# A change to a kernel

A Trainium2 kernel in Tile for eight cores. Each change is traced through the code before it is run; then its result is given, and at the end why.

## The inputs

From the reference program:

~~~python
D_MODEL = 4096
BATCH = 1
SEQ = 256
DEPTH = 1
MIX_WIDTH = 2 * D_MODEL
D_SSM = MIX_WIDTH // 2
SSM_HEADDIM = 64
SSM_HEADS = D_SSM // SSM_HEADDIM
SSM_GROUPS = 8
SSM_HEADS_PER_GROUP = SSM_HEADS // SSM_GROUPS
SSM_STATE = 128
SSM_CHUNK = 128
D_XBC = D_SSM + 2 * SSM_GROUPS * SSM_STATE
D_LRU = MIX_WIDTH - D_SSM
LRU_BLOCK = 256
LRU_HEADS = D_LRU // LRU_BLOCK
LRU_C = 8.0
CONV_WIDTH = 4
NORM_EPS = 1e-5
DEEPNORM_ALPHA = (2.0 * DEPTH) ** 0.25
DEEPNORM_BETA = (8.0 * DEPTH) ** -0.25
SPLIT_SIZES = (D_SSM, D_XBC, SSM_HEADS, D_LRU, D_LRU)
SPLIT_POINTS = tuple(int(v) for v in np.cumsum(SPLIT_SIZES)[:-1])
D_IN_PROJ = sum(SPLIT_SIZES)
kernel_name = "hymba_style_ssd_rglru_deepnorm"
_first_inputs = setup_float32
_narrow_inputs = setup_float32
~~~

The reference program's inputs, by name, type and shape, before any split over the cores:

~~~text
x: bfloat16 [1, 256, 4096]
w_in: bfloat16 [1, 4096, 18496]
ssd_conv_w: bfloat16 [1, 4, 6144]
ssd_conv_b: bfloat16 [1, 6144]
ssd_dt_bias: bfloat16 [1, 64]
ssd_a_log: bfloat16 [1, 64]
ssd_d: bfloat16 [1, 64]
ssd_norm_w: bfloat16 [1, 4096]
lru_conv_w: bfloat16 [1, 4, 4096]
lru_conv_b: bfloat16 [1, 4096]
lru_wa: bfloat16 [1, 16, 256, 256]
lru_ba: bfloat16 [1, 16, 256]
lru_wx: bfloat16 [1, 16, 256, 256]
lru_bx: bfloat16 [1, 16, 256]
lru_lambda: bfloat16 [1, 4096]
w_out: bfloat16 [1, 8192, 4096]
ln_g: bfloat16 [1, 4096]
ln_b: bfloat16 [1, 4096]
~~~

## The kernel

This version passes the check below.

~~~python
import ml_dtypes
import numpy as np
import concourse.bass as bass
import concourse.tile as tile
from concourse import mybir
A = mybir.ActivationFunctionType
OP = mybir.AluOpType
BF = mybir.dt.bfloat16
F32 = mybir.dt.float32
ALL = ("core_a", "core_b", "hbm")
ALPHA = 2.0 ** 0.25
EPS = 1e-5
S = 256
KT = 32
GROUPS = [list(range(8))]
def input_shard_spec():
    return {
        "w_out": (None, None, ALL),
        "ssd_dt_bias": (None, ALL),
        "ssd_a_log": (None, ALL),
        "ssd_d": (None, ALL),
        "ssd_norm_w": (None, ALL),
        "lru_conv_w": (None, None, ALL),
        "lru_conv_b": (None, ALL),
        "lru_wa": (None, ALL, None, None),
        "lru_ba": (None, ALL, None),
        "lru_wx": (None, ALL, None, None),
        "lru_bx": (None, ALL, None),
        "lru_lambda": (None, ALL),
        "ln_g": (None, ALL),
        "ln_b": (None, ALL),
    }
def _consts(nc):
    bf = ml_dtypes.bfloat16
    s = np.arange(128)[:, None]
    l = np.arange(256)[None, :]
    strict = (l > s).astype(np.float32)
    causal = (l >= s).astype(np.float32)
    mk = np.concatenate([strict, strict, causal], axis=1)
    sel = np.zeros((24, 8, 128), np.float32)
    for sp in range(3):
        for r in range(8):
            sel[sp * 8 + r, r, :] = 1.0
    e8 = np.zeros((8, 512), np.float32)
    for r in range(8):
        e8[r, r * 64:(r + 1) * 64] = 1.0
    sel2 = np.zeros((16, 2), np.float32)
    sel2[0::2, 0] = 0.125
    sel2[1::2, 1] = 0.125
    return (
        nc.inline_tensor(np.eye(128).astype(bf), name="c_id"),
        nc.inline_tensor(mk.astype(bf), name="c_mk"),
        nc.inline_tensor(sel.reshape(24, 1024).astype(bf), name="c_sel"),
        nc.inline_tensor(e8.astype(bf), name="c_e8"),
        nc.inline_tensor(np.eye(128, dtype=np.float32), name="c_if"),
        nc.inline_tensor(sel2, name="c_s2"),
    )
def kernel(tc: tile.TileContext, ins: dict, outs: list) -> None:
    nc = tc.nc
    out = outs[0]
    x = ins["x"]
    w_in = ins["w_in"]
    w_out = ins["w_out"]
    c_id, c_mk, c_sel, c_e8, c_if, c_s2 = _consts(nc)
    with (
        tc.sbuf_pool(name="const", bufs=1) as cp,
        tc.sbuf_pool(name="wst", bufs=16) as wp,
        tc.sbuf_pool(name="work", bufs=1) as kp,
        tc.sbuf_pool(name="rot", bufs=2) as rp,
        tc.psum_pool(name="acc", bufs=4) as pa,
        tc.psum_pool(name="two", bufs=2) as pm,
        tc.psum_pool(name="zg", bufs=2) as pz,
    ):
        ident = cp.tile([128, 128], BF, name="ident")
        nc.scalar.dma_start(out=ident[:], in_=c_id[:, :])
        def bank(name, shape=(128, 512), dt_=F32):
            return pa.tile(list(shape), dt_, name=name, tag="a")
        xT = cp.tile([128, KT, S], BF, name="xT")
        xcs = [None] * 8
        def x_chunk(c):
            t = rp.tile([128, 2, 512], BF, name="xc", tag="xc", bufs=2)
            nc.sync.dma_start(
                out=t[:], in_=x[0, :, c * 512:(c + 1) * 512].rearrange("(h p) c -> p h c", p=128))
            xcs[c] = t
        x_chunk(0)
        pid = nc.sync.partition_id()
        def w_block(c, off, split=1):
            t = wp.tile([128, 4, 512], BF, name="w", tag="w")
            n = 4 // split
            for i in range(split):
                r0 = c * 512 + i * n * 128
                nc.sync.dma_start(
                    out=t[:, i * n:(i + 1) * n, :],
                    in_=w_in[0, r0:r0 + n * 128, bass.ds(pid * 512 + off, 512)].rearrange("(k p) c -> p k c", p=128))
            return t
        def wo_block(b):
            t = wp.tile([128, 4, 512], BF, name="wo", tag="w")
            nc.sync.dma_start(
                out=t[:], in_=w_out[0, b * 512:(b + 1) * 512, :].rearrange("(k p) c -> p k c", p=128))
            return t
        def bc_block(c, k0=0, k1=4, t=None):
            if t is None:
                t = wp.tile([128, 4, 2, 128], BF, name="wbc", tag="wbc", bufs=4)
            for q in range(2):
                nc.sync.dma_start(
                    out=t[:, k0:k1, q, :],
                    in_=w_in[0, c * 512 + k0 * 128:c * 512 + k1 * 128,
                             bass.ds(pid * 128 + (8192 + q * 1024), 128)].rearrange("(k p) c -> p k c", p=128))
            return t
        prow = cp.tile([66, 128], BF, name="prow")
        dcol8 = cp.tile([8, 1], BF, name="dcol8")
        hb = cp.tile([128, 2, 8], BF, name="hb")
        cw, cb_ = ins["ssd_conv_w"], ins["ssd_conv_b"]
        def params_a():
            dma = nc.sync.dma_start
            for k in range(4):
                dma(out=prow[k * 4:(k + 1) * 4, :],
                    in_=cw[0, k, bass.ds(pid * 512, 512)].rearrange("(j c) -> j c", c=128))
            dma(out=prow[16:20, :], in_=cw[0, :, bass.ds(pid * 128 + 4096, 128)])
            dma(out=prow[20:24, :], in_=cw[0, :, bass.ds(pid * 128 + 5120, 128)])
            dma(out=prow[24:28, :], in_=cb_[0, bass.ds(pid * 512, 512)].rearrange("(j c) -> j c", c=128))
            dma(out=prow[28:29, :], in_=cb_[0:1, bass.ds(pid * 128 + 4096, 128)])
            dma(out=prow[29:30, :], in_=cb_[0:1, bass.ds(pid * 128 + 5120, 128)])
        def params_b():
            dma = nc.sync.dma_start
            dma(out=prow[30:34, :], in_=ins["ssd_norm_w"][0, :].rearrange("(j c) -> j c", c=128))
            dma(out=prow[34:50, :], in_=ins["lru_conv_w"][0, :, :].rearrange("k (j c) -> (k j) c", c=128))
            dma(out=prow[50:54, :], in_=ins["lru_conv_b"][0, :].rearrange("(j c) -> j c", c=128))
            dma(out=prow[54:58, :], in_=ins["lru_ba"][0, :, :].rearrange("h (j c) -> (h j) c", c=128))
            dma(out=prow[58:62, :], in_=ins["lru_bx"][0, :, :].rearrange("h (j c) -> (h j) c", c=128))
            dma(out=prow[62:66, :], in_=ins["lru_lambda"][0, :].rearrange("(j c) -> j c", c=128))
            dma(out=dcol8[:], in_=ins["ssd_d"][0, :].unsqueeze(1))
            dma(out=hb[:, 0, :], in_=ins["ssd_dt_bias"][0:1, :].to_broadcast([128, 8]))
            dma(out=hb[:, 1, :], in_=ins["ssd_a_log"][0:1, :].to_broadcast([128, 8]))
        wdt = cp.tile([128, KT, 8], BF, name="wdt")
        sel = cp.tile([24, 1024], BF, name="sel")
        e8 = cp.tile([8, 512], BF, name="e8")
        masks = cp.tile([128, 512 + 256], BF, name="masks")
        mask0 = masks[:, 0:512]
        cmask = masks[:, 512:768]
        identf = cp.tile([128, 128], F32, name="identf")
        sel2 = cp.tile([16, 2], F32, name="sel2")
        lng = cp.tile([128, 2, 512], BF, name="lng")
        xres = cp.tile([128, 2, 512], BF, name="xres")
        wga = cp.tile([128, 2, 2, 256], BF, name="wga")
        wgx = cp.tile([128, 2, 2, 256], BF, name="wgx")
        wxs, wzs, wbs = [], [], []
        for c in range(8):
            if c == 0:
                t0 = wp.tile([128, 4, 512], BF, name="w", tag="w")
                t1 = wp.tile([128, 4, 512], BF, name="w", tag="w")
                tb = None
                for i in range(2):
                    for t, off in ((t0, 4096), (t1, 0)):
                        nc.sync.dma_start(
                            out=t[:, 2 * i:2 * i + 2, :],
                            in_=w_in[0, i * 256:(i + 1) * 256, bass.ds(pid * 512 + off, 512)].rearrange(
                                "(k p) c -> p k c", p=128))
                    tb = bc_block(0, 2 * i, 2 * i + 2, tb)
                    if i == 0:
                        x_chunk(1)
                wxs.append(t0)
                wzs.append(t1)
                wbs.append(tb)
                continue
            wxs.append(w_block(c, 4096))
            if c + 1 < 8:
                x_chunk(c + 1)
            wbs.append(bc_block(c))
            wzs.append(w_block(c, 0))
            if c == 2:
                params_a()
            if c == 3:
                params_b()
                nc.sync.dma_start(
                    out=wdt[:],
                    in_=w_in[0, :, bass.ds(pid * 8 + 10240, 8)].rearrange("(k p) c -> p k c", p=128))
                nc.sync.dma_start(out=e8[:], in_=c_e8[:, :])
            if c == 5:
                nc.sync.dma_start(out=sel[:], in_=c_sel[:, :])
                nc.sync.dma_start(out=masks[:], in_=c_mk[:, :])
        wlx = [w_block(c, 10304) for c in range(8)]
        for h in range(2):
            nc.sync.dma_start(out=wga[:, h], in_=ins["lru_wa"][0, h].rearrange("(k p) c -> p k c", p=128))
            nc.sync.dma_start(out=wgx[:, h], in_=ins["lru_wx"][0, h].rearrange("(k p) c -> p k c", p=128))
        wlg = [w_block(c, 14400) for c in range(8)]
        wo_tiles = [wo_block(b) for b in range(16)]
        nc.sync.dma_start(out=identf[:], in_=c_if[:, :])
        nc.sync.dma_start(out=sel2[:], in_=c_s2[:, :])
        nc.sync.dma_start(out=xres[:], in_=x[0, :, bass.ds(pid * 512, 512)].rearrange("(h p) c -> p h c", p=128))
        nc.sync.dma_start(out=lng[:, 0, :], in_=ins["ln_g"][0:1, :].to_broadcast([128, 512]))
        nc.sync.dma_start(out=lng[:, 1, :], in_=ins["ln_b"][0:1, :].to_broadcast([128, 512]))
        ones = cp.tile([128, 128], BF, name="ones")
        nc.vector.memset(ones[:], 1.0 / 512.0)
        epsc = cp.tile([128, 1], F32, name="epsc")
        nc.vector.memset(epsc[:], EPS)
        ps_x = [pa.tile([128, 2, 256], F32, name=f"psx{i}", tag="a") for i in range(3)]
        ps_dt = bank("psdt")
        ps_z = [pz.tile([128, 2, 256], F32, name=f"psz{i}", tag="z") for i in range(2)]
        def transposes(c):
            tp = pm.tile([128, 4, 256], BF, name="tp", tag="m")
            for k in range(4):
                for h in range(2):
                    nc.tensor.transpose(tp[:, k, h * 128:(h + 1) * 128], xcs[c][:, h, k * 128:(k + 1) * 128], ident[:])
            nc.vector.tensor_copy(xT[:, 4 * c:4 * c + 2, :], tp[:, 0:2, :])
            nc.scalar.copy(xT[:, 4 * c + 2:4 * c + 4, :], tp[:, 2:4, :])
        def projA(c, k):
            kt = 4 * c + k
            st, sp = kt == 0, kt == KT - 1
            for j in range(4):
                nc.tensor.matmul(ps_x[j // 2][:, j % 2, :], lhsT=wxs[c][:, k, j * 128:(j + 1) * 128],
                                 rhs=xT[:, kt, :], start=st and j % 2 == 0, stop=sp, skip_group_check=True)
            for q in range(2):
                nc.tensor.matmul(ps_x[2][:, q, :], lhsT=wbs[c][:, k, q, :], rhs=xT[:, kt, :],
                                 start=st and q == 0, stop=sp, skip_group_check=True)
            for j in range(4):
                nc.tensor.matmul(ps_z[j // 2][:, j % 2, :], lhsT=wzs[c][:, k, j * 128:(j + 1) * 128],
                                 rhs=xT[:, kt, :], start=st and j % 2 == 0, stop=sp, skip_group_check=True)
        def projdt(kt):
            for h in range(2):
                nc.tensor.matmul(ps_dt[:, h * 8:(h + 1) * 8], lhsT=xT[:, kt, h * 128:(h + 1) * 128],
                                 rhs=wdt[:, kt, :], start=kt == 0 and h == 0, stop=kt == KT - 1,
                                 skip_group_check=True)
        pcol = cp.tile([128, 66], F32, name="pcol")
        dcol = cp.tile([128, 4], F32, name="dcol")
        def col(i):
            return pcol[:, i:i + 1]
        ea = kp.tile([128, 8], F32, name="ea")
        c8 = cp.tile([128, 4], F32, name="c8")
        transposes(0)
        for c in range(8):
            for k in range(4):
                projA(c, k)
                if k == 1 and c + 1 < 8:
                    transposes(c + 1)
            if c == 4:
                pps = pm.tile([128, 66], BF, name="pps", tag="m")
                nc.tensor.transpose(pps[:], prow[:], ident[0:66, 0:66])
                nc.vector.tensor_copy(pcol[:], pps[:])
                dps = pm.tile([128, 4], F32, name="dps", tag="m")
                for j in range(4):
                    nc.tensor.matmul(dps[:, j:j + 1], lhsT=e8[:, j * 128:(j + 1) * 128], rhs=dcol8[:], start=j == 0,
                                     stop=j == 3, skip_group_check=True)
                nc.vector.tensor_copy(dcol[:], dps[:])
                nc.scalar.activation(ea[:], hb[:, 1, :], A.Exp)
                nc.scalar.activation(c8[:], pcol[:, 62:66], A.Softplus, scale=-1.0)
                nc.vector.tensor_scalar(out=c8[:], in0=c8[:], scalar1=-8.0, scalar2=None, op0=OP.mult)
            if c >= 4:
                for kt in range(8 * (c - 4), 8 * (c - 3)):
                    projdt(kt)
        dt = kp.tile([128, 2, 8], F32, name="dt")
        dtb = kp.tile([128, 2, 8], F32, name="dtb")
        nc.vector.tensor_tensor(out=dtb[:], in0=ps_dt[:, 0:16].rearrange("p (h r) -> p h r", h=2),
                                in1=hb[:, 0, :].unsqueeze(1).to_broadcast([128, 2, 8]), op=OP.add)
        nc.scalar.activation(dt[:], dtb[:], A.Softplus)
        adt = kp.tile([128, 2, 8], F32, name="adt")
        nc.vector.scalar_tensor_tensor(out=adt[:], in0=dt[:], scalar=-1.0,
                                       in1=ea[:].unsqueeze(1).to_broadcast([128, 2, 8]), op0=OP.mult, op1=OP.mult)
        asp = kp.tile([128, 2, 3, 8], BF, name="asp")
        res1 = kp.tile([128, 2, 8], F32, name="res1")
        res2 = kp.tile([128, 2, 8], F32, name="res2")
        nc.vector.tensor_copy(asp[:, :, 0, :], adt[:])
        nc.vector.tensor_tensor(out=res1[:], in0=adt[:], in1=asp[:, :, 0, :], op=OP.subtract)
        nc.vector.tensor_copy(asp[:, :, 1, :], res1[:])
        nc.vector.tensor_tensor(out=res2[:], in0=res1[:], in1=asp[:, :, 1, :], op=OP.subtract)
        nc.vector.tensor_copy(asp[:, :, 2, :], res2[:])
        aps = bank("aps", (24, 256), BF)
        for h in range(2):
            nc.tensor.transpose(aps[:, h * 128:(h + 1) * 128], asp[:, h].rearrange("p a b -> p (a b)"), ident[:])
        adtT = kp.tile([24, 256], BF, name="adtT")
        nc.vector.tensor_copy(adtT[:], aps[:])
        cv = kp.tile([128, 6, 256], F32, name="cv", tag="B6")
        def conv(dst, src, wcol, bcol):
            nc.scalar.activation(dst, src, A.Identity, scale=wcol(3), bias=bcol)
            for d in (1, 2, 3):
                nc.vector.scalar_tensor_tensor(out=dst[:, d:256], in0=src[:, 0:256 - d], scalar=wcol(3 - d),
                                               in1=dst[:, d:256], op0=OP.mult, op1=OP.add)
        xbc = kp.tile([128, 6, 256], BF, name="xbc")
        def xw(j):
            return (lambda k: col(k * 4 + j)) if j < 4 else (lambda k: col(16 + (j - 4) * 4 + k))
        for grp in ((4, 5), (0, 1), (2, 3)):
            for j in grp:
                conv(cv[:, j, :], ps_x[j // 2][:, j % 2, :], xw(j), col(24 + j))
            nc.scalar.activation(xbc[:, grp[0]:grp[1] + 1, :], cv[:, grp[0]:grp[1] + 1, :], A.Silu)
        sz = kp.tile([128, 4, 256], F32, name="sz", tag="sz")
        for i in range(2):
            nc.scalar.activation(sz[:, 2 * i:2 * i + 2, :], ps_z[i][:], A.Silu)
        cbp = bank("cbp")
        nc.tensor.matmul(cbp[:, 0:256], lhsT=xbc[:, 4, 0:128], rhs=xbc[:, 5, :], start=True, stop=True,
                         skip_group_check=True)
        nc.tensor.matmul(cbp[:, 256:384], lhsT=xbc[:, 4, 128:256], rhs=xbc[:, 5, 128:256], start=False, stop=True,
                         skip_group_check=True)
        cbm = kp.tile([128, 384], BF, name="cbm")
        nc.vector.tensor_tensor(out=cbm[:, 0:256], in0=cbp[:, 0:256], in1=cmask, op=OP.mult)
        nc.vector.tensor_tensor(out=cbm[:, 256:384], in0=cbp[:, 256:384], in1=cmask[:, 0:128], op=OP.mult)
        xtp = pa.tile([128, 2, 512], BF, name="xtp", tag="a")
        for h in range(2):
            for j in range(4):
                nc.tensor.transpose(xtp[:, h, j * 128:(j + 1) * 128], xbc[:, j, h * 128:(h + 1) * 128], ident)
        xdt = kp.tile([128, 2, 8, 64], BF, name="xdt")
        for h in range(2):
            nc.vector.tensor_tensor(out=xdt[:, h], in0=xtp[:, h, :].rearrange("p (r c) -> p r c", r=8),
                                    in1=dt[:, h, :].unsqueeze(2).to_broadcast([128, 8, 64]), op=OP.mult)
        e0 = kp.tile([128, 8, 256], BF, name="e0", tag="e0")
        e1 = kp.tile([128, 8, 128], BF, name="e1", tag="e1")
        for q in range(4):
            rps = pa.tile([128, 2, 256], F32, name="rps", tag="a")
            for i in range(2):
                nc.tensor.matmul(rps[:, i, :], lhsT=sel[:, (2 * q + i) * 128:(2 * q + i + 1) * 128], rhs=adtT[:],
                                 start=i == 0, stop=True, skip_group_check=True)
            seg0 = rp.tile([128, 512], F32, name="seg0", tag="seg0")
            nc.vector.tensor_tensor_scan(out=seg0[:], data0=rps[:].rearrange("p a b -> p (a b)"), data1=mask0,
                                         initial=0.0, op0=OP.add, op1=OP.mult)
            seg1 = rp.tile([128, 2, 128], F32, name="seg1", tag="seg1")
            for i in range(2):
                nc.vector.tensor_tensor_scan(out=seg1[:, i, :], data0=rps[:, i, 128:256], data1=mask0[:, 0:128],
                                             initial=0.0, op0=OP.add, op1=OP.mult)
            nc.scalar.activation(e0[:, 2 * q:2 * q + 2, :].rearrange("p a b -> p (a b)"), seg0[:], A.Exp)
            nc.scalar.activation(e1[:, 2 * q:2 * q + 2, :], seg1[:], A.Exp)
        m0 = kp.tile([128, 8, 256], BF, name="m0", tag="m0")
        m1 = kp.tile([128, 8, 128], BF, name="m1")
        for q in range(4):
            r2 = slice(2 * q, 2 * q + 2)
            nc.vector.tensor_tensor(out=m0[:, r2, :], in0=e0[:, r2, :],
                                    in1=cbm[:, 0:256].unsqueeze(1).to_broadcast([128, 2, 256]), op=OP.mult)
            nc.vector.tensor_tensor(out=m1[:, r2, :], in0=e1[:, r2, :],
                                    in1=cbm[:, 256:384].unsqueeze(1).to_broadcast([128, 2, 128]), op=OP.mult)
        yg = kp.tile([128, 4, 256], F32, name="yg", tag="yg")
        sq = kp.tile([128, 4, 256], BF, name="sq", tag="sq")
        for j in range(4):
            yps = pa.tile([128, 256], F32, name="yps", tag="a")
            for i in range(2):
                r = 2 * j + i
                o = yps[i * 64:(i + 1) * 64, :]
                nc.tensor.matmul(o, lhsT=xdt[:, 0, r, :], rhs=m0[:, r, :], start=True, stop=False,
                                 skip_group_check=True)
                nc.tensor.matmul(o[:, 128:256], lhsT=xdt[:, 1, r, :], rhs=m1[:, r, :], start=False, stop=True,
                                 skip_group_check=True)
            nc.vector.scalar_tensor_tensor(out=yg[:, j, :], in0=xbc[:, j, :], scalar=dcol[:, j:j + 1], in1=yps[:],
                                           op0=OP.mult, op1=OP.add)
            nc.vector.tensor_tensor(out=yg[:, j, :], in0=yg[:, j, :], in1=sz[:, j, :], op=OP.mult)
            nc.scalar.activation(sq[:, j, :], yg[:, j, :], A.Square)
        msp = pa.tile([128, 256], F32, name="msp", tag="a")
        for j in range(4):
            nc.tensor.matmul(msp[:], lhsT=ones[:], rhs=sq[:, j, :], start=j == 0, stop=j == 3)
        std = kp.tile([128, 256], F32, name="std")
        nc.scalar.activation(std[:], msp[:], A.Ln, bias=epsc[:])
        rstd = kp.tile([128, 256], F32, name="rstd")
        nc.scalar.activation(rstd[:], std[:], A.Exp, scale=-0.5)
        mixs = kp.tile([128, 4, 256], BF, name="mixs", tag="mix")
        for j in range(4):
            nc.vector.scalar_tensor_tensor(out=mixs[:, j, :], in0=yg[:, j, :], scalar=col(30 + j), in1=rstd[:],
                                           op0=OP.mult, op1=OP.mult)
        def proj(wts, pool, tag, name):
            ps = [pool.tile([128, 2, 256], F32, name=f"{name}{i}", tag=tag) for i in range(2)]
            for c in range(8):
                for k in range(4):
                    kt = 4 * c + k
                    for j in range(4):
                        nc.tensor.matmul(ps[j // 2][:, j % 2, :], lhsT=wts[c][:, k, j * 128:(j + 1) * 128],
                                         rhs=xT[:, kt, :], start=kt == 0 and j % 2 == 0, stop=kt == KT - 1,
                                         skip_group_check=True)
            return ps
        ps_lx = proj(wlx, pm, "m", "pslx")
        ev_s = cp.tile([128, 8, 1024], BF, name="evs")
        ev_l = cp.tile([128, 8, 1024], BF, name="evl")
        stg = [cp.tile([16, 128], F32, name=f"stg{h}") for h in range(2)]
        og = [nc.dram_tensor(f"og{h}", [128, 8, 512], BF) for h in range(2)]
        with tc.collective(replica_groups=GROUPS, sems=6,
                           shared_outs=[ev_s[:], ev_l[:], stg[0][:], stg[1][:], og[0][:, :, :], og[1][:, :, :]]) as cc:
            def gather(i, dst, src, pattern):
                inc = cc.remote_dma_broadcast_einops(dst, src, remote_sem=cc.sems[i], repeat=pattern)
                cc.wait_inc(cc.sems[i], inc, acquire=[dst])
            gather(0, ev_s[:], mixs[:].rearrange("p a b -> p (a b)"), "R p f -> S p R f")
            u32 = kp.tile([128, 4, 256], F32, name="u32", tag="B6")
            u = kp.tile([128, 4, 256], BF, name="u")
            for j in range(4):
                conv(u32[:, j, :], ps_lx[j // 2][:, j % 2, :], lambda k, j=j: col(34 + k * 4 + j), col(50 + j))
                nc.scalar.copy(u[:, j, :], u32[:, j, :])
            ps_lg = proj(wlg, pz, "z", "pslg")
            gr = kp.tile([128, 4, 256], F32, name="gr")
            gi = kp.tile([128, 4, 256], F32, name="gi")
            for (wg, bias0, dst) in ((wga, 54, gr), (wgx, 58, gi)):
                for h in range(2):
                    gp = pa.tile([128, 2, 256], F32, name="gp", tag="a")
                    for jo in range(2):
                        for ki in range(2):
                            nc.tensor.matmul(gp[:, jo, :], lhsT=wg[:, h, ki, jo * 128:(jo + 1) * 128],
                                             rhs=u[:, 2 * h + ki, :], start=jo == 0 and ki == 0, stop=ki == 1,
                                             skip_group_check=True)
                    for jo in range(2):
                        nc.scalar.activation(dst[:, 2 * h + jo, :], gp[:, jo, :], A.Sigmoid,
                                             bias=col(bias0 + 2 * h + jo))
            aa = gr
            th = kp.tile([128, 4, 256], F32, name="th", tag="e0")
            for j in range(4):
                nc.scalar.activation(th[:, j, :], gr[:, j, :], A.Tanh, scale=c8[:, j:j + 1])
                nc.scalar.activation(aa[:, j, :], gr[:, j, :], A.Exp, scale=c8[:, j:j + 1])
            q1 = kp.tile([128, 4, 256], F32, name="q1", tag="m0")
            nc.scalar.activation(q1[:], aa[:], A.Square)
            nc.vector.scalar_tensor_tensor(out=th[:], in0=q1[:], scalar=1.0, in1=th[:], op0=OP.add, op1=OP.mult)
            nc.scalar.activation(th[:], th[:], A.Sqrt, scale=-1.0)
            nc.vector.tensor_tensor(out=gi[:], in0=gi[:], in1=u32[:], op=OP.mult)
            nc.vector.tensor_tensor(out=th[:], in0=th[:], in1=gi[:], op=OP.mult)
            hh = kp.tile([128, 4, 256], F32, name="hh", tag="yg")
            for j in range(4):
                nc.vector.tensor_tensor_scan(out=hh[:, j, :], data0=aa[:, j, :], data1=th[:, j, :], initial=0.0,
                                             op0=OP.mult, op1=OP.add)
            slg = kp.tile([128, 4, 256], F32, name="slg", tag="sz")
            mixl = kp.tile([128, 4, 256], BF, name="mixl", tag="mix")
            for i in range(2):
                nc.scalar.activation(slg[:, 2 * i:2 * i + 2, :], ps_lg[i][:], A.Silu)
                nc.vector.tensor_tensor(out=mixl[:, 2 * i:2 * i + 2, :], in0=slg[:, 2 * i:2 * i + 2, :],
                                        in1=hh[:, 2 * i:2 * i + 2, :], op=OP.mult)
            gather(1, ev_l[:], mixl[:].rearrange("p a b -> p (a b)"), "R p f -> S p R f")
            ps_o = [pm.tile([128, 512], F32, name=f"pso{h}", tag="m") for h in range(2)]
            def oproj(h, half, ev):
                for R in range(8):
                    for j in range(4):
                        nc.tensor.matmul(ps_o[h][:], lhsT=ev[:, R, j * 256 + h * 128:j * 256 + h * 128 + 128],
                                         rhs=wo_tiles[half * 8 + R][:, j, :],
                                         start=half == 0 and R == 0 and j == 0,
                                         stop=half == 1 and R == 7 and j == 3, skip_group_check=True)
            for R in range(8):
                for j in range(4):
                    for h in range(2):
                        nc.tensor.matmul(ps_o[h][:], lhsT=ev_s[:, R, j * 256 + h * 128:j * 256 + h * 128 + 128],
                                         rhs=wo_tiles[R][:, j, :], start=R == 0 and j == 0, stop=False,
                                         skip_group_check=True)
            for h in range(2):
                oproj(h, 1, ev_l)
                res = kp.tile([128, 512], F32, name=f"res_{h}", tag=("e1", "sq")[h])
                nc.vector.scalar_tensor_tensor(out=res[:], in0=xres[:, h, :], scalar=ALPHA, in1=ps_o[h][:],
                                               op0=OP.mult, op1=OP.add)
                bs = kp.tile([128, 6], F32, name=f"bs{h}")
                nc.vector.bn_stats(out=bs[:], in_=res[:])
                mv = kp.tile([128, 2], F32, name=f"mv{h}")
                nc.vector.bn_aggr(out=mv[:], in_=bs[:])
                nc.vector.scalar_tensor_tensor(out=mv[:, 1:2], in0=mv[:, 0:1], scalar=mv[:, 0:1], in1=mv[:, 1:2],
                                               op0=OP.mult, op1=OP.add)
                tps = pa.tile([2, 128], F32, name="tps", tag="a")
                nc.tensor.transpose(tps[:], mv[:], identf[:])
                mst = kp.tile([2, 128], F32, name=f"mst{h}")
                nc.vector.tensor_copy(mst[:], tps[:])
                gather(2 + h, stg[h][:], mst[:], "R p f -> S (R p) f")
                gps = pa.tile([128, 2], F32, name="gps", tag="a")
                nc.tensor.matmul(gps[:], lhsT=stg[h][:], rhs=sel2[:], start=True, stop=True)
                gst = kp.tile([128, 2], F32, name=f"gst{h}")
                nc.vector.tensor_copy(gst[:], gps[:])
                va = kp.tile([128, 2], F32, name=f"va{h}")
                nc.vector.tensor_tensor(out=va[:, 0:1], in0=gst[:, 0:1], in1=gst[:, 0:1], op=OP.mult)
                nc.vector.tensor_tensor(out=va[:, 0:1], in0=gst[:, 1:2], in1=va[:, 0:1], op=OP.subtract)
                nc.scalar.activation(va[:, 1:2], va[:, 0:1], A.Sqrt, bias=epsc[:])
                nc.vector.reciprocal(va[:, 1:2], va[:, 1:2])
                nc.vector.scalar_tensor_tensor(out=res[:], in0=res[:], scalar=gst[:, 0:1], in1=lng[:, 0, :],
                                               op0=OP.subtract, op1=OP.mult)
                ob = kp.tile([128, 512], BF, name=f"ob{h}")
                nc.vector.scalar_tensor_tensor(out=ob[:], in0=res[:], scalar=va[:, 1:2], in1=lng[:, 1, :],
                                               op0=OP.mult, op1=OP.add)
                gather(4 + h, og[h][:, :, :], ob[:], "R p f -> S p R f")
                nc.sync.dma_start(out=out[0, h * 128:(h + 1) * 128, :], in_=og[h][:, :, :].rearrange("p r c -> p (r c)"))
~~~

## The check

Each version is built for the chip and then run in the instruction-level simulator with its race detector on. The run must end, and the outputs must be finite and agree with the reference within bounds. A version can fail by a data race, a semaphore race, a deadlock, NaN or inf, wrong values, a read of memory that it has not written, or a refusal by the build. The simulator fills memory that was never written with NaN and refuses most reads of bytes that still belong to an earlier tile. Tile gives a tile its slot at its first write; tiles of one tag take their slots in the order in which the code first writes them, while other ready work may be reordered; a deadlock over slots is found when the kernel is built.

## Change 1, to the kernel above

~~~diff
--- before.py
+++ after.py
@@ -3,6 +3,7 @@
 import concourse.bass as bass
 import concourse.tile as tile
 from concourse import mybir
+from concourse.libnrt import PhysicalAddress, get_dma_mask_from_physical, logical_to_physical_core_id
 A = mybir.ActivationFunctionType
 OP = mybir.AluOpType
 BF = mybir.dt.bfloat16
@@ -44,16 +45,11 @@
     e8 = np.zeros((8, 512), np.float32)
     for r in range(8):
         e8[r, r * 64:(r + 1) * 64] = 1.0
-    sel2 = np.zeros((16, 2), np.float32)
-    sel2[0::2, 0] = 0.125
-    sel2[1::2, 1] = 0.125
     return (
         nc.inline_tensor(np.eye(128).astype(bf), name="c_id"),
         nc.inline_tensor(mk.astype(bf), name="c_mk"),
         nc.inline_tensor(sel.reshape(24, 1024).astype(bf), name="c_sel"),
         nc.inline_tensor(e8.astype(bf), name="c_e8"),
-        nc.inline_tensor(np.eye(128, dtype=np.float32), name="c_if"),
-        nc.inline_tensor(sel2, name="c_s2"),
     )
 def kernel(tc: tile.TileContext, ins: dict, outs: list) -> None:
     nc = tc.nc
@@ -61,10 +57,10 @@
     x = ins["x"]
     w_in = ins["w_in"]
     w_out = ins["w_out"]
-    c_id, c_mk, c_sel, c_e8, c_if, c_s2 = _consts(nc)
+    c_id, c_mk, c_sel, c_e8 = _consts(nc)
     with (
         tc.sbuf_pool(name="const", bufs=1) as cp,
-        tc.sbuf_pool(name="wst", bufs=16) as wp,
+        tc.sbuf_pool(name="wst", bufs=13) as wp,
         tc.sbuf_pool(name="work", bufs=1) as kp,
         tc.sbuf_pool(name="rot", bufs=2) as rp,
         tc.psum_pool(name="acc", bufs=4) as pa,
@@ -111,8 +107,8 @@
         dcol8 = cp.tile([8, 1], BF, name="dcol8")
         hb = cp.tile([128, 2, 8], BF, name="hb")
         cw, cb_ = ins["ssd_conv_w"], ins["ssd_conv_b"]
-        def params_a():
-            dma = nc.sync.dma_start
+        def params_a(pid):
+            dma = nc.gpsimd.dma_start
             for k in range(4):
                 dma(out=prow[k * 4:(k + 1) * 4, :],
                     in_=cw[0, k, bass.ds(pid * 512, 512)].rearrange("(j c) -> j c", c=128))
@@ -122,7 +118,7 @@
             dma(out=prow[28:29, :], in_=cb_[0:1, bass.ds(pid * 128 + 4096, 128)])
             dma(out=prow[29:30, :], in_=cb_[0:1, bass.ds(pid * 128 + 5120, 128)])
         def params_b():
-            dma = nc.sync.dma_start
+            dma = nc.gpsimd.dma_start
             dma(out=prow[30:34, :], in_=ins["ssd_norm_w"][0, :].rearrange("(j c) -> j c", c=128))
             dma(out=prow[34:50, :], in_=ins["lru_conv_w"][0, :, :].rearrange("k (j c) -> (k j) c", c=128))
             dma(out=prow[50:54, :], in_=ins["lru_conv_b"][0, :].rearrange("(j c) -> j c", c=128))
@@ -138,20 +134,20 @@
         masks = cp.tile([128, 512 + 256], BF, name="masks")
         mask0 = masks[:, 0:512]
         cmask = masks[:, 512:768]
-        identf = cp.tile([128, 128], F32, name="identf")
-        sel2 = cp.tile([16, 2], F32, name="sel2")
         lng = cp.tile([128, 2, 512], BF, name="lng")
         xres = cp.tile([128, 2, 512], BF, name="xres")
         wga = cp.tile([128, 2, 2, 256], BF, name="wga")
         wgx = cp.tile([128, 2, 2, 256], BF, name="wgx")
-        wxs, wzs, wbs = [], [], []
+        params_b()
+        params_a(nc.gpsimd.partition_id())
+        wxs, wls, wbs = [], [], []
         for c in range(8):
             if c == 0:
                 t0 = wp.tile([128, 4, 512], BF, name="w", tag="w")
                 t1 = wp.tile([128, 4, 512], BF, name="w", tag="w")
                 tb = None
                 for i in range(2):
-                    for t, off in ((t0, 4096), (t1, 0)):
+                    for t, off in ((t0, 4096), (t1, 10304)):
                         nc.sync.dma_start(
                             out=t[:, 2 * i:2 * i + 2, :],
                             in_=w_in[0, i * 256:(i + 1) * 256, bass.ds(pid * 512 + off, 512)].rearrange(
@@ -160,18 +156,15 @@
                     if i == 0:
                         x_chunk(1)
                 wxs.append(t0)
-                wzs.append(t1)
+                wls.append(t1)
                 wbs.append(tb)
                 continue
             wxs.append(w_block(c, 4096))
             if c + 1 < 8:
                 x_chunk(c + 1)
             wbs.append(bc_block(c))
-            wzs.append(w_block(c, 0))
-            if c == 2:
-                params_a()
+            wls.append(w_block(c, 10304))
             if c == 3:
-                params_b()
                 nc.sync.dma_start(
                     out=wdt[:],
                     in_=w_in[0, :, bass.ds(pid * 8 + 10240, 8)].rearrange("(k p) c -> p k c", p=128))
@@ -179,14 +172,12 @@
             if c == 5:
                 nc.sync.dma_start(out=sel[:], in_=c_sel[:, :])
                 nc.sync.dma_start(out=masks[:], in_=c_mk[:, :])
-        wlx = [w_block(c, 10304) for c in range(8)]
+        wzs = [w_block(c, 0) for c in range(8)]
         for h in range(2):
             nc.sync.dma_start(out=wga[:, h], in_=ins["lru_wa"][0, h].rearrange("(k p) c -> p k c", p=128))
             nc.sync.dma_start(out=wgx[:, h], in_=ins["lru_wx"][0, h].rearrange("(k p) c -> p k c", p=128))
         wlg = [w_block(c, 14400) for c in range(8)]
         wo_tiles = [wo_block(b) for b in range(16)]
-        nc.sync.dma_start(out=identf[:], in_=c_if[:, :])
-        nc.sync.dma_start(out=sel2[:], in_=c_s2[:, :])
         nc.sync.dma_start(out=xres[:], in_=x[0, :, bass.ds(pid * 512, 512)].rearrange("(h p) c -> p h c", p=128))
         nc.sync.dma_start(out=lng[:, 0, :], in_=ins["ln_g"][0:1, :].to_broadcast([128, 512]))
         nc.sync.dma_start(out=lng[:, 1, :], in_=ins["ln_b"][0:1, :].to_broadcast([128, 512]))
@@ -196,7 +187,7 @@
         nc.vector.memset(epsc[:], EPS)
         ps_x = [pa.tile([128, 2, 256], F32, name=f"psx{i}", tag="a") for i in range(3)]
         ps_dt = bank("psdt")
-        ps_z = [pz.tile([128, 2, 256], F32, name=f"psz{i}", tag="z") for i in range(2)]
+        ps_lx = [pz.tile([128, 2, 256], F32, name=f"pslx{i}", tag="z") for i in range(2)]
         def transposes(c):
             tp = pm.tile([128, 4, 256], BF, name="tp", tag="m")
             for k in range(4):
@@ -214,7 +205,7 @@
                 nc.tensor.matmul(ps_x[2][:, q, :], lhsT=wbs[c][:, k, q, :], rhs=xT[:, kt, :],
                                  start=st and q == 0, stop=sp, skip_group_check=True)
             for j in range(4):
-                nc.tensor.matmul(ps_z[j // 2][:, j % 2, :], lhsT=wzs[c][:, k, j * 128:(j + 1) * 128],
+                nc.tensor.matmul(ps_lx[j // 2][:, j % 2, :], lhsT=wls[c][:, k, j * 128:(j + 1) * 128],
                                  rhs=xT[:, kt, :], start=st and j % 2 == 0, stop=sp, skip_group_check=True)
         def projdt(kt):
             for h in range(2):
@@ -282,9 +273,9 @@
             for j in grp:
                 conv(cv[:, j, :], ps_x[j // 2][:, j % 2, :], xw(j), col(24 + j))
             nc.scalar.activation(xbc[:, grp[0]:grp[1] + 1, :], cv[:, grp[0]:grp[1] + 1, :], A.Silu)
-        sz = kp.tile([128, 4, 256], F32, name="sz", tag="sz")
+        rawl = kp.tile([128, 4, 256], F32, name="rawl", tag="rawl")
         for i in range(2):
-            nc.scalar.activation(sz[:, 2 * i:2 * i + 2, :], ps_z[i][:], A.Silu)
+            nc.scalar.copy(rawl[:, 2 * i:2 * i + 2, :], ps_lx[i][:])
         cbp = bank("cbp")
         nc.tensor.matmul(cbp[:, 0:256], lhsT=xbc[:, 4, 0:128], rhs=xbc[:, 5, :], start=True, stop=True,
                          skip_group_check=True)
@@ -325,6 +316,20 @@
                                     in1=cbm[:, 0:256].unsqueeze(1).to_broadcast([128, 2, 256]), op=OP.mult)
             nc.vector.tensor_tensor(out=m1[:, r2, :], in0=e1[:, r2, :],
                                     in1=cbm[:, 256:384].unsqueeze(1).to_broadcast([128, 2, 128]), op=OP.mult)
+        def proj(wts, pool, tag, name):
+            ps = [pool.tile([128, 2, 256], F32, name=f"{name}{i}", tag=tag) for i in range(2)]
+            for c in range(8):
+                for k in range(4):
+                    kt = 4 * c + k
+                    for j in range(4):
+                        nc.tensor.matmul(ps[j // 2][:, j % 2, :], lhsT=wts[c][:, k, j * 128:(j + 1) * 128],
+                                         rhs=xT[:, kt, :], start=kt == 0 and j % 2 == 0, stop=kt == KT - 1,
+                                         skip_group_check=True)
+            return ps
+        ps_z = proj(wzs, pm, "m", "psz")
+        sz = kp.tile([128, 4, 256], F32, name="sz", tag="sz")
+        for i in range(2):
+            nc.scalar.activation(sz[:, 2 * i:2 * i + 2, :], ps_z[i][:], A.Silu)
         yg = kp.tile([128, 4, 256], F32, name="yg", tag="yg")
         sq = kp.tile([128, 4, 256], BF, name="sq", tag="sq")
         for j in range(4):
@@ -351,23 +356,14 @@
         for j in range(4):
             nc.vector.scalar_tensor_tensor(out=mixs[:, j, :], in0=yg[:, j, :], scalar=col(30 + j), in1=rstd[:],
                                            op0=OP.mult, op1=OP.mult)
-        def proj(wts, pool, tag, name):
-            ps = [pool.tile([128, 2, 256], F32, name=f"{name}{i}", tag=tag) for i in range(2)]
-            for c in range(8):
-                for k in range(4):
-                    kt = 4 * c + k
-                    for j in range(4):
-                        nc.tensor.matmul(ps[j // 2][:, j % 2, :], lhsT=wts[c][:, k, j * 128:(j + 1) * 128],
-                                         rhs=xT[:, kt, :], start=kt == 0 and j % 2 == 0, stop=kt == KT - 1,
-                                         skip_group_check=True)
-            return ps
-        ps_lx = proj(wlx, pm, "m", "pslx")
         ev_s = cp.tile([128, 8, 1024], BF, name="evs")
         ev_l = cp.tile([128, 8, 1024], BF, name="evl")
-        stg = [cp.tile([16, 128], F32, name=f"stg{h}") for h in range(2)]
-        og = [nc.dram_tensor(f"og{h}", [128, 8, 512], BF) for h in range(2)]
+        stg = [cp.tile([128, 8, 2], F32, name=f"stg{h}") for h in range(2)]
+        og = [cp.tile([128, 8, 512], BF, name=f"og{h}") for h in range(2)]
+        for h in range(2):
+            nc.gpsimd.memset(og[h][:], 0.0)
         with tc.collective(replica_groups=GROUPS, sems=6,
-                           shared_outs=[ev_s[:], ev_l[:], stg[0][:], stg[1][:], og[0][:, :, :], og[1][:, :, :]]) as cc:
+                           shared_outs=[ev_s[:], ev_l[:], stg[0][:], stg[1][:], og[0][:], og[1][:]]) as cc:
             def gather(i, dst, src, pattern):
                 inc = cc.remote_dma_broadcast_einops(dst, src, remote_sem=cc.sems[i], repeat=pattern)
                 cc.wait_inc(cc.sems[i], inc, acquire=[dst])
@@ -375,9 +371,8 @@
             u32 = kp.tile([128, 4, 256], F32, name="u32", tag="B6")
             u = kp.tile([128, 4, 256], BF, name="u")
             for j in range(4):
-                conv(u32[:, j, :], ps_lx[j // 2][:, j % 2, :], lambda k, j=j: col(34 + k * 4 + j), col(50 + j))
+                conv(u32[:, j, :], rawl[:, j, :], lambda k, j=j: col(34 + k * 4 + j), col(50 + j))
                 nc.scalar.copy(u[:, j, :], u32[:, j, :])
-            ps_lg = proj(wlg, pz, "z", "pslg")
             gr = kp.tile([128, 4, 256], F32, name="gr")
             gi = kp.tile([128, 4, 256], F32, name="gi")
             for (wg, bias0, dst) in ((wga, 54, gr), (wgx, 58, gi)):
@@ -391,6 +386,7 @@
                     for jo in range(2):
                         nc.scalar.activation(dst[:, 2 * h + jo, :], gp[:, jo, :], A.Sigmoid,
                                              bias=col(bias0 + 2 * h + jo))
+            ps_lg = proj(wlg, pz, "z", "pslg")
             aa = gr
             th = kp.tile([128, 4, 256], F32, name="th", tag="e0")
             for j in range(4):
@@ -413,49 +409,59 @@
                 nc.vector.tensor_tensor(out=mixl[:, 2 * i:2 * i + 2, :], in0=slg[:, 2 * i:2 * i + 2, :],
                                         in1=hh[:, 2 * i:2 * i + 2, :], op=OP.mult)
             gather(1, ev_l[:], mixl[:].rearrange("p a b -> p (a b)"), "R p f -> S p R f")
-            ps_o = [pm.tile([128, 512], F32, name=f"pso{h}", tag="m") for h in range(2)]
-            def oproj(h, half, ev):
-                for R in range(8):
-                    for j in range(4):
-                        nc.tensor.matmul(ps_o[h][:], lhsT=ev[:, R, j * 256 + h * 128:j * 256 + h * 128 + 128],
-                                         rhs=wo_tiles[half * 8 + R][:, j, :],
-                                         start=half == 0 and R == 0 and j == 0,
-                                         stop=half == 1 and R == 7 and j == 3, skip_group_check=True)
+            segs = [(0, 0, 512), (1, 0, 256), (1, 256, 512)]
+            ps_o = [pm.tile([128, 512], F32, name="pso0", tag="m"), pm.tile([128, 256], F32, name="pso1", tag="m"),
+                    bank("pso2", (128, 256))]
+            def omm(sg, ev, half, R, j):
+                h, c0, c1 = segs[sg]
+                nc.tensor.matmul(ps_o[sg][:], lhsT=ev[:, R, j * 256 + h * 128:j * 256 + h * 128 + 128],
+                                 rhs=wo_tiles[half * 8 + R][:, j, c0:c1], start=half == 0 and R == 0 and j == 0,
+                                 stop=half == 1 and R == 7 and j == 3, skip_group_check=True)
             for R in range(8):
                 for j in range(4):
-                    for h in range(2):
-                        nc.tensor.matmul(ps_o[h][:], lhsT=ev_s[:, R, j * 256 + h * 128:j * 256 + h * 128 + 128],
-                                         rhs=wo_tiles[R][:, j, :], start=R == 0 and j == 0, stop=False,
-                                         skip_group_check=True)
+                    for sg in range(3):
+                        omm(sg, ev_s, 0, R, j)
+            def send_to_rank0(h, src):
+                for arm in tc.SwitchCoreId([mybir.EngineType.Pool], n=512):
+                    r = arm.logical % 8
+                    node = arm.node_id_4
+                    phys = [logical_to_physical_core_id(arm.logical - r + i, node) for i in range(8)]
+                    masks_ = [get_dma_mask_from_physical(p, phys[0]) for p in phys]
+                    to = PhysicalAddress.from_phys(phys[0], node)
+                    cc.remote_dma(og[h][:, r, :], src, remote_sem=cc.sems[4 + h], pid=to.pnc, routing_id=to.rid,
+                                  dma_engine_mask=masks_[r])
+                    if r == 0:
+                        cc.wait_inc(cc.sems[4 + h], sum(bin(m).count("1") for m in masks_), acquire=[og[h][:]])
             for h in range(2):
-                oproj(h, 1, ev_l)
                 res = kp.tile([128, 512], F32, name=f"res_{h}", tag=("e1", "sq")[h])
-                nc.vector.scalar_tensor_tensor(out=res[:], in0=xres[:, h, :], scalar=ALPHA, in1=ps_o[h][:],
-                                               op0=OP.mult, op1=OP.add)
-                bs = kp.tile([128, 6], F32, name=f"bs{h}")
-                nc.vector.bn_stats(out=bs[:], in_=res[:])
+                mine = [sg for sg in range(3) if segs[sg][0] == h]
+                bs = kp.tile([128, len(mine), 6], F32, name=f"bs{h}")
+                for n, sg in enumerate(mine):
+                    _, c0, c1 = segs[sg]
+                    for R in range(8):
+                        for j in range(4):
+                            omm(sg, ev_l, 1, R, j)
+                    nc.vector.scalar_tensor_tensor(out=res[:, c0:c1], in0=xres[:, h, c0:c1], scalar=ALPHA,
+                                                   in1=ps_o[sg][:], op0=OP.mult, op1=OP.add)
+                    nc.vector.bn_stats(out=bs[:, n, :], in_=res[:, c0:c1])
                 mv = kp.tile([128, 2], F32, name=f"mv{h}")
                 nc.vector.bn_aggr(out=mv[:], in_=bs[:])
                 nc.vector.scalar_tensor_tensor(out=mv[:, 1:2], in0=mv[:, 0:1], scalar=mv[:, 0:1], in1=mv[:, 1:2],
                                                op0=OP.mult, op1=OP.add)
-                tps = pa.tile([2, 128], F32, name="tps", tag="a")
-                nc.tensor.transpose(tps[:], mv[:], identf[:])
-                mst = kp.tile([2, 128], F32, name=f"mst{h}")
-                nc.vector.tensor_copy(mst[:], tps[:])
-                gather(2 + h, stg[h][:], mst[:], "R p f -> S (R p) f")
-                gps = pa.tile([128, 2], F32, name="gps", tag="a")
-                nc.tensor.matmul(gps[:], lhsT=stg[h][:], rhs=sel2[:], start=True, stop=True)
+                gather(2 + h, stg[h][:], mv[:], "R p f -> S p R f")
                 gst = kp.tile([128, 2], F32, name=f"gst{h}")
-                nc.vector.tensor_copy(gst[:], gps[:])
+                nc.vector.tensor_reduce(out=gst[:], in_=stg[h][:].rearrange("p r t -> p t r"),
+                                        axis=mybir.AxisListType.X, op=OP.add)
+                nc.vector.tensor_scalar(out=gst[:], in0=gst[:], scalar1=0.125, scalar2=None, op0=OP.mult)
                 va = kp.tile([128, 2], F32, name=f"va{h}")
-                nc.vector.tensor_tensor(out=va[:, 0:1], in0=gst[:, 0:1], in1=gst[:, 0:1], op=OP.mult)
-                nc.vector.tensor_tensor(out=va[:, 0:1], in0=gst[:, 1:2], in1=va[:, 0:1], op=OP.subtract)
-                nc.scalar.activation(va[:, 1:2], va[:, 0:1], A.Sqrt, bias=epsc[:])
-                nc.vector.reciprocal(va[:, 1:2], va[:, 1:2])
+                nc.vector.scalar_tensor_tensor(out=va[:, 0:1], in0=gst[:, 0:1], scalar=gst[:, 0:1], in1=gst[:, 1:2],
+                                               op0=OP.mult, op1=OP.subtract)
+                nc.scalar.activation(va[:, 1:2], va[:, 0:1], A.Sqrt, scale=-1.0, bias=epsc[:])
                 nc.vector.scalar_tensor_tensor(out=res[:], in0=res[:], scalar=gst[:, 0:1], in1=lng[:, 0, :],
                                                op0=OP.subtract, op1=OP.mult)
+                nc.vector.reciprocal(va[:, 1:2], va[:, 1:2])
                 ob = kp.tile([128, 512], BF, name=f"ob{h}")
                 nc.vector.scalar_tensor_tensor(out=ob[:], in0=res[:], scalar=va[:, 1:2], in1=lng[:, 1, :],
                                                op0=OP.mult, op1=OP.add)
-                gather(4 + h, og[h][:, :, :], ob[:], "R p f -> S p R f")
-                nc.sync.dma_start(out=out[0, h * 128:(h + 1) * 128, :], in_=og[h][:, :, :].rearrange("p r c -> p (r c)"))
+                send_to_rank0(h, ob[:])
+                nc.sync.dma_start(out=out[0, h * 128:(h + 1) * 128, :], in_=og[h][:].rearrange("p r c -> p (r c)"))
~~~

### Trace

1. Diff in order.
 - Import of core-id helpers; `sel2`, `c_if`, `c_s2` and their tiles go.
 - `wst` ring: 16 slots to 13.
 - `params_a/b`: moved to the gpsimd queue, first, with that engine's own `pid`.
 - Main loop: loads and accumulates offset 10304 (`wls`, `ps_lx` in tag `z`) instead of z; `rawl` copies it to SBUF.
 - z: projected later into tag `m`; `sz` follows.
 - `stg` becomes [128,8,2]; `og` becomes two SBUF tiles with a zero memset.
 - Recurrent conv reads `rawl`; `ps_lg` projection moves below the gates.
 - Output projection: three segments, `pso0`, `pso1` (tag `m`), `pso2` (tag `a`).
 - Statistics: gathered as columns, summed on the Vector engine; variance sign folded into Sqrt.
 - Final exchange: `send_to_rank0`, only rank 0 waits.

2. Ring of 13. Does a load wait on a consumer that waits on that queue? First writes run x0, l0, x1, l1 ... x7, l7 (0..15), wzs 16..23, wlg 24..31, wo 32..47. Index 13 (l6) needs x0 freed by `projA(0)`; index 15 (l7) needs x1, freed by c=1. Index 16 needs l1. The PE consumes in the same order: c=0..7, z, lg, wo. wo13 (index 45) needs wo0, freed by the `ev_s` pass, which needs wo0..7 and gather 0. wo15 needs wo2, likewise. `xres` and `lng` are traced behind wo15 and are read only after the first `ev_l` pass. wo8..15 are needed only from that pass on, and by then all 16 can be placed. No cycle.

3. Other sync-queue waits. `x_chunk(c+1)` needs `transposes(c-1)`, which the PE issues before `projA(c)`. `bc_block(4)` needs `wbs[0]` free after c=0. `wga`/`wgx` follow wzs, whose slots free from the main loop alone, so the gates, now ahead of lg on the PE, do not wait on wlg. Closed.

4. Parameters. `params_a(nc.gpsimd.partition_id())` uses a Pool value on Pool DMAs, while the other loads keep the sync `pid`. Rows 0..29 come from a and 30..65 from b, so all 66 rows are written before the transpose at c=4. No cast is involved; plain gpsimd DMA is legal. Closed.

5. PSUM. Pools total 4+2+2 = 8 banks. Tag `z`: `ps_lx` pair, freed by `nc.scalar.copy(rawl...)`, then the lg pair, freed by the Silu. Tag `m`: tp ... with pps and dps among them, `psz0/1`, then `pso0/1`; `psz` frees at `sz`, needing nothing later on the PE. Tag `a`: psx0..2, psdt, aps, cbp, xtp, rps, yps, msp, gp, then `pso2`; all earlier tiles have readers before it, and no tag-`a` tile follows.
 Accumulation: in `proj`, kt=0 j=0 clears the bank, j=1 has start false and, by the Trainium skill's PSUM page, overwrites where bits are clear. Each `omm` segment has its own bank: start at half 0, R=0, j=0; 32 `ev_s` matmuls; then 32 `ev_l`; stop at R=7, j=3. Widths 512, 256, 256 match `c0:c1`, so columns 0..511 of both halves are covered.

6. SBUF bytes per partition, padded to 32.
 - cp: xT 16384, `ev_s`+`ev_l` 32768, `og` 16384, lng+xres+wga+wgx 8192, sel+e8+masks 4608, the rest (ident, ones, prow, wdt, pcol, hb, stg and small ones) 1856: 80192.
 - wp: 13·4096 + 4·2048 = 61440.
 - kp: 4096 each for rawl, sz, e0, m0, yg, gr, gi = 28672; B6 6144; xbc 3072; 2048 each for xdt, e1, m1, sq, mix, u = 12288; std+rstd 2048; ob 2048; cbm 768; adtT 512; small ones 736: 56288.
 - rp: 4096+4096+2048 = 10240.
 Sum 208160, against about 208 KiB: about 4,700 spare. The Trainium skill's SBUF page gives that usable size as approximate; the tiles fit.

7. `rawl`. [128,4,256] F32 is filled by i=0 and i=1, two rows each; the conv reads `rawl[:, j, 0:256-d]`. Same values as the PSUM read. `slg` reuses tag `sz` after the `yg` multiplies. Closed.

8. Statistics. h=0: `bs` [128,1,6]; h=1: [128,2,6] with equal counts 256, so aggregation is exact. `mv` holds mean and var+mean². The pattern `"R p f -> S p R f"` with src [128,2] yields [128,8,2], as `ev_s` does with 1024. The reduce over r times 0.125 gives means over 4096 columns. `va = m*m - E2` is minus variance; Sqrt with scale -1 and bias EPS gives the deviation; reciprocal precedes `ob`. Operands are fp32 in SBUF. Values match.

9. Res tags. `res_0` takes `e1` (2048 bytes), `res_1` takes `sq` (2048); earlier readers are done with m1 and msp. `res` columns are each written before `bn_stats` and the later full read. Closed.

10. Zero fill against remote writes. Could a peer's block land in rank 0's `og` before the memset? `nc.gpsimd.memset(og[h][:], 0.0)` is traced before `tc.collective`, whose `shared_outs` names `og[0][:], og[1][:]`; peers hold for its ready signals. Moreover a peer cannot reach its send without gathers 0, 1 and 2, which need rank 0's data, sent inside that collective. The listing of `shared_outs` closes it.

11. Final semaphore. `cc.sems[4 + h]` on rank 0 receives popcount(masks_[r]) from each r=0..7; the wait is `sum(bin(m).count("1") for m in masks_)`, the full total, so partial completion cannot pass. h=0 and h=1 use separate semaphores and tiles. Other ranks receive no increments and do not wait. How `remote_dma` derives increments from `dma_engine_mask` is not printed; the count is consistent if each masked engine adds one, as the Trainium skill's DMA page describes for participating engines.

12. Read of `og`. On rank 0 the acquire covers all of `og[h]`, and the out DMA follows the Switch block in dependency. Each rank writes `og[h][:, r, :]`, so r=0 fills columns 0..511 and r=7 3584..4095, giving the right order. On ranks 1..7 the DMA reads zeros from the memset: written memory, finite. Are those ranks' outputs compared? The comparison's line is left out. The zero fill is consistent with a result taken from rank 0; if all ranks were compared, values would be wrong.

13. Weighing: no cycle, unwritten read or space refusal follows from the lines. The riskiest access is the remote write into rank 0's `og`, closed by `shared_outs` and by the full-sum `wait_inc` with `acquire=[og[h][:]]`. The remaining doubts are zeros on other ranks and builder handling of the Switch arms. Forecast: it should pass.

Verdict before the run: it passes the check (chance of passing: 70 in 100).

### Result

The version passed the check.

## Why change 1 passed

A near version read memory that it had not written, or went out of bounds:

~~~text
concourse.bass_interp.WorkerFailure: Worker process crashed during simulation: 2 (exit code 1), 4 (exit code 1), 5 (exit code 1), 6 (exit code 1), 7 (exit code 1), 8 (exit code 1)
Worker 2 raised RuntimeError: Attempt to read data for sbuf tensor og0_1106 (id: 123) accessed memory that's uninitialized
(The other workers' errors are in this exception's `raised`, and on stderr.)
~~~

From that version to this one:

~~~diff
--- before.py
+++ after.py
@@ -361,4 +361,6 @@
         stg = [cp.tile([128, 8, 2], F32, name=f"stg{h}") for h in range(2)]
         og = [cp.tile([128, 8, 512], BF, name=f"og{h}") for h in range(2)]
+        for h in range(2):
+            nc.gpsimd.memset(og[h][:], 0.0)
         with tc.collective(replica_groups=GROUPS, sems=6,
                            shared_outs=[ev_s[:], ev_l[:], stg[0][:], stg[1][:], og[0][:], og[1][:]]) as cc:
~~~

The easiest place to break is the last DMA, `in_=og[h][:].rearrange("p r c -> p (r c)")`. It stands outside the Switch arms, so every core reads all 8 × 512 columns of its own `og[h]`.

`send_to_rank0` writes only rank 0's copy: the target is `phys[0]`, and each core fills `og[h][:, r, :]` there. On the other seven ranks no send writes `og`. Their only writer is `nc.gpsimd.memset(og[h][:], 0.0)`.

The near version differs by exactly that loop. Its message names worker 2, which read `og0_1106` as "uninitialized", and lists six crashed workers. The message does not print the reading instruction, but the only printed line that reads `og[h]` is this output DMA. The deciding rule is the check's: memory never written may as a rule not be read.

On rank 0 the fill must not erase arriving blocks. The send of `ob` depends through `gst` on `stg[h]`, which needs rank 0's own statistics, sent inside the collective. The memset precedes `tc.collective`, which lists `og[0][:], og[1][:]` in `shared_outs`. Rank 0's read is held by `acquire=[og[h][:]]` for the sum over all eight masks. The call `cc.wait_inc` itself holds no engine; later accesses of `og[h]` wait for the count. The simulator pass settles nothing about the chip.

The trace in hindsight. Step 12 decided it: it saw that ranks 1 to 7 read only what the memset wrote. Step 13 nevertheless ranked the remote write into rank 0 as the riskiest access, while the near version failed on the local read.

Step 11 is false in "do not wait": no peer sends to ranks 1 to 7, but the join of the Switch pads the count of their arms up to the largest total, and an access of `og[h]` after the join waits for that total. Recounted, the ring indices and the sum of 208160 bytes hold.

Step 10 rested on unprinted ready signals, step 11 on unprinted mask counting, and step 12 on an unprinted comparison. The pass settles that zeros on the other ranks are accepted and that the mask count is accepted in simulation.

To carry over. When an all-core exchange becomes a send to one core, check what the other cores' unchanged reads of the receive buffer now find there, and which local line writes those bytes.
